# A change to a kernel

A Trainium2 kernel in raw Bass. Each change is traced through the code before it is run; then its result is given, and at the end why.

## The inputs

From the reference program:

~~~python
D_MODEL = 1024
BATCH = 1
SEQ = 512
DEPTH = 2
DEC_BATCH = 8
DEC_SEQ = 1
PAST_LEN = 1024
PAGE_SIZE = 128
N_PAGES = PAST_LEN // PAGE_SIZE
RG_WIDTH = D_MODEL
RG_BLOCKS = 8
RG_BLOCK_W = RG_WIDTH // RG_BLOCKS
RG_CONV_W = 4
RG_C = 8.0
GLA_HEADS = 4
GLA_DK = D_MODEL // (2 * GLA_HEADS)
GLA_DV = D_MODEL // GLA_HEADS
GLA_RANK = 16
GLA_TAU = 16.0
GLA_CHUNK = 64
NSA_HEADS = 16
NSA_KV_HEADS = 4
NSA_HPG = NSA_HEADS // NSA_KV_HEADS
NSA_DH = D_MODEL // NSA_HEADS
CMP_BLOCK = 32
CMP_STRIDE = 16
CMP_RATIO = CMP_BLOCK // CMP_STRIDE
SEL_BLOCK = 64
TOP_N = 16
WINDOW = 512
NSA_Q_BLOCK = 64
D_FF = ((8 * D_MODEL + 3 * 256 - 1) // (3 * 256)) * 256
KV_W = 2 * NSA_KV_HEADS * NSA_DH
IN_SIZES = (RG_WIDTH, RG_WIDTH,
            GLA_HEADS * GLA_DK, GLA_HEADS * GLA_DK, GLA_HEADS * GLA_DV, GLA_HEADS * GLA_DV, GLA_RANK,
            NSA_HEADS * NSA_DH, KV_W, KV_W, KV_W, 3 * NSA_HEADS,
            3 * D_MODEL)
D_IN = sum(IN_SIZES)
EPS = 1e-6
NEG = -1e30
~~~

The reference program's inputs, by name, type and shape:

~~~text
x_prompt: float32 [1, 512, 1024]
x_sample: float32 [8, 1, 1024]
cache_cmp_kv: float32 [2, 80, 128, 2, 4, 64]
cache_slc_kv: float32 [2, 80, 128, 2, 4, 64]
cache_win_kv: float32 [2, 8, 512, 2, 4, 64]
state_gla: float32 [2, 8, 4, 128, 256]
state_rglru: float32 [2, 8, 1024]
state_conv: float32 [2, 8, 3, 1024]
page_table: int32 [8, 8]
norm_mix_g: float32 [2, 1024]
w_in: float32 [2, 1024, 10816]
rg_conv_w: float32 [2, 4, 1024]
rg_conv_b: float32 [2, 1024]
rg_w_a: float32 [2, 8, 128, 128]
rg_b_a: float32 [2, 1024]
rg_w_x: float32 [2, 8, 128, 128]
rg_b_x: float32 [2, 1024]
rg_lambda: float32 [2, 1024]
gla_w_a: float32 [2, 16, 512]
gla_b_a: float32 [2, 512]
gla_norm_g: float32 [2, 256]
nsa_q_norm_g: float32 [2, 64]
nsa_k_norm_g: float32 [2, 3, 64]
nsa_phi_k: float32 [2, 32, 64, 64]
nsa_phi_v: float32 [2, 32, 64, 64]
nsa_cmp_pe: float32 [2, 2, 32, 64]
w_rg_out: float32 [2, 1024, 1024]
w_gla_out: float32 [2, 1024, 1024]
w_nsa_out: float32 [2, 1024, 1024]
w_out: float32 [2, 1024, 1024]
norm_ffn_g: float32 [2, 1024]
w_ffn_gate: float32 [2, 1024, 2816]
w_ffn_up: float32 [2, 1024, 2816]
w_ffn_down: float32 [2, 2816, 1024]
~~~

## The kernel

This version passes the check below. Parts that the changes do not touch are left out, as marked.

~~~python
import numpy as np
import concourse.bass as bass
from concourse import mybir
F32 = mybir.dt.float32
U8 = mybir.dt.uint8
I32 = mybir.dt.int32
U32 = mybir.dt.uint32
ALU = mybir.AluOpType
ACT = mybir.ActivationFunctionType
AX = mybir.AxisListType
P = 128
DM, T, NB, L = 1024, 512, 8, 2
TA = T + NB
KT = DM // P
NT = T // P
GH, DK, DV, RANK = 4, 128, 256, 16
NH, G, HPG, DH = 16, 4, 4, 64
KVW = 2 * G * DH
PAST, PAGE, WIN = 1024, 128, 512
NPG = PAST // PAGE
STR, SEL = 16, 64
# ... lines 22 to 30 left out
for _n, _w in (("rgy", DM), ("rgx", DM), ("gq", 512), ("gk", 512), ("gv", 1024), ("gr", 1024), ("ga", RANK),
               ("nq", DM), ("cmp", KVW), ("slc", KVW), ("win", KVW), ("gate", 3 * NH), ("merge", 3 * DM)):
    IN[_n] = _at
# ... lines 34 to 39 stand in the diff
               ("jj", 14), ("crow", 4), ("srow", 1), ("own8", 8), ("qsl", 8), ("nqsl", 8)):
    CC[_n] = (_at, _w)
    _at += _w
NCC = _at
# ... lines 44 to 84 left out
class Own:
    def __init__(self, eng, sem, count):
        self.eng, self.sem, self.count = eng, sem, count
    def tick(self, ins):
        ins.then_inc(self.sem, 1)
        self.count[0] += 1
        return self.count[0]
    def wait(self, n=None):
        self.eng.wait_ge(self.sem, self.count[0] if n is None else n)
    def __call__(self, ins):
        self.tick(ins)
        self.wait()
# ... lines 97 to 152 left out
NSLOT = 3
GAP = 64
GAW = GAP + RANK
def build(nc, A, O, C):
    sems = {}
    def sem(name):
        if name not in sems:
            sems[name] = nc.alloc_semaphore(name)
        return sems[name]
    def sb(name, shape, dt=F32):
        return nc.alloc_sbuf_tensor(name, shape, dt)
    con = sb("con", [P, NCC])
    lmask = sb("lmask", [P, 8 * P], U8)
    xT, hT, oaT, obT, ocT = (sb(n, [P, KT, TA]) for n in ("xT", "hT", "oaT", "obT", "ocT"))
    ring = sb("ring", [P, NSLOT, KT * 512])
    par = sb("par", [P, P])
# ... lines 169 to 177 left out
    ARENA = 15728
    arena = sb("arena", [P, ARENA])
    pair = [nc.alloc_psum_tensor(f"pair{i}", [P, 2, 512], F32) for i in range(4)]
    bank = [pair[i // 2][:, i % 2, :] for i in range(8)]
# ... lines 182 to 184 left out
    def both(i):
        return pair[i][:, :, 0:HA]
    def two(ap):
        return ap.rearrange("p (a b) -> p a b", a=2)
# ... lines 189 to 191 left out
    ident, ones, blk = c("ident"), c("ones"), c("blk")
# ... lines 193 to 195 left out
        def take(self, *dims):
            n = int(np.prod(dims))
            assert self.at + n <= self.end, (self.at, n, self.end)
            v = self.flat[:, self.at:self.at + n]
            self.at += n
            if len(dims) == 2:
                v = v.rearrange("p (a b) -> p a b", a=dims[0])
            if len(dims) == 3:
                v = v.rearrange("p (a b c) -> p a b c", a=dims[0], b=dims[1])
            if len(dims) == 4:
                v = v.rearrange("p (a b c d) -> p a b c d", a=dims[0], b=dims[1], c=dims[2])
            return v
    def flat(t):
# ... lines 209 to 214 stand in the diff
    def pieces(name):
        if name == "ga":
            return 2
        return 4 if name.startswith("mo") and name.endswith("2") else 2 * KT if name.startswith("nq") else 1
    def slab_view(name):
        _, _, rt, _, w = SLABS[name]
        i = names.index(name)
# ... lines 222 to 228 stand in the diff
            key = (n, int(d[0]), int(d[1]), 1)
        elif n == "gv":
            key = (n, int(d), NT)
        elif n in ("slc", "win", "cmp"):
# ... lines 233 to 239 left out
        elif n in ("fg", "fu"):
# ... lines 241 to 244 left out
    def load_slab(eng, name, l):
        t, r0, rt, c0, w = SLABS[name]
# ... lines 247 to 249 left out
        got = sem(f"slab_in{i % NSLOT}")
        src = A[t][l][r0 * P:(r0 + rt) * P, c0:c0 + w]
# ... lines 252 to 254 left out
        if name == "ga":
            for at, col, n in ((0, IN["gate"], GAP), (GAP, IN["ga"], RANK)):
                eng.dma_start(slab_view(name)[:, :, at:at + n], A[t][l][:, col:col + n].rearrange("(k p) n -> p k n", p=P)
                              ).then_inc(got, 16)
            return
        if name.startswith("nq"):
            for k in range(KT):
                v = src[k * P:(k + 1) * P].rearrange("p (a h c) -> p a h c", a=2, h=HPG)
                d = slab_view(name)[:, k, :].rearrange("p (h a c) -> p a h c", a=2, h=HPG)
                for a in range(2):
                    eng.dma_start(d[:, a], v[:, a]).then_inc(got, 16)
            return
        v = src.rearrange("(gp a h d) n -> gp a d h n", gp=2, a=2, h=HPG)
        for gp in range(2):
            for a in range(2):
                eng.dma_start(slab_view(name)[a * DH:(a + 1) * DH, gp * 4:gp * 4 + 4, :],
                              v[gp, a]).then_inc(got, 16)
# ... lines 272 to 278 stand in the diff
        i = TI[key] - 2
        if key[0] == "fd":
            i = TI[("fd", 0)] - 1 if key[1] < 4 else TI[key] - 4
        if i < 0:
            return
        for e in ("act", "dve"):
            if key[0] == "fd" or TILES[i][1] == e:
# ... lines 286 to 300 stand in the diff
        big = pair[proj_pair(key)][:, 0, :]
        rows = P if tt < NT else NB
# ... lines 303 to 320 left out
    STEPS = MERGE_STEPS + WO_STEPS + FFN_STEPS + DOWN_STEPS
    N_WO, N_FFN = len(MERGE_STEPS), len(MERGE_STEPS) + len(WO_STEPS)
    NTH = {key: q for q, key in enumerate(STEPS)}
# ... lines 324 to 336 left out
    def sums_done(q, name):
        return sem("st_sums"), SUMS_BEFORE[q] + sums_of(q).index(name) + 1
# ... lines 339 to 364 left out
    def product(pe, q, prod, wsum, inputs, made=None):
# ... lines 366 to 389 left out
    def weight_sums(dve, q, wsum):
# ... lines 391 to 394 left out
        done = sem("st_weights")
# ... lines 396 to 402 left out
        at = SETS.index(name)
        before = 4 * at + (MADE_MERGED["T4"] - 4 if at > SETS.index("wo") else 0)
        return sem("st_inputs"), before + (MADE_MERGED if name == "wo" else MADE_X)[t]
    def input_sums(dve, name, inputs):
        x, xsum = inputs[name]
        n, done = input_made(name, "T3")[1] - 1, sem("st_inputs")
# ... lines 409 to 419 left out
    def merged_second(dve, i, inputs):
        x, xsum = inputs["wo"]
        done, n = input_made("wo", "T1")
# ... lines 423 to 452 left out
    def added_sums(dve, q, t, u1, u2, u5):
        c_, done = quarters_of(t), sem("st_sums")
# ... lines 455 to 472 left out
    def open_slab(pe, name):
        s, v = slab_ready(name)
        pe.wait_ge(s, v)
        return slab_view(name)
# ... lines 477 to 479 left out
        return ap.unsqueeze(1).to_broadcast([ap.shape[0], n, ap.shape[1]])
    xr = arena[:, 0:5 * DM].rearrange("p (t n) -> p t n", t=5)
# ... lines 482 to 491 stand in the diff
                for b2 in range(2):
                    src = A["page_table"][2 * ct + b2].unsqueeze(1).to_broadcast([NPG, 8]).unsqueeze(2)
                    sp.dma_start(pg_in[b2 * 64:b2 * 64 + 64, ct:ct + 1], src,
# ... lines 495 to 527 stand in the diff
    def spread_roots_pe(pe, tag):
        pe.wait_ge(*normed(tag, "ms", 2))
        for tt, n in TOKENS:
            last = pe.matmul(bank[ROOT_PAIR[tag] * 2 + tt // NT][:, tt % NT * P:tt % NT * P + n], rstd[0:n, 1, tt:tt + 1].to_broadcast([n, P]),
                             ident[0:n, 0:n], start=True, stop=True)
        last.then_inc(sem("norm_sum"), 1)
    def square_tile(act, tag, k):
        if k >= 2:
            act.wait_ge(*normed(tag, "sum", max(k - 2, 1)))
        act.activation(tag_sq[tag][k % 2], xT[:, k, :], ACT.Square).then_inc(sem("norm_sq"), 1)
    def add_square(dve, tag, k, ms):
        dve.wait_ge(*normed(tag, "sq", k + 1))
        if k >= 2:
            dve.wait_ge(*normed(tag, "sum", k - 1))
        dve.tensor_tensor(ms, tag_sq[tag][0] if k == 1 else ms, tag_sq[tag][k % 2], ALU.add
                          ).then_inc(sem("norm_sum"), 1)
# ... lines 544 to 546 left out
    def norm_root(act, tag):
        act.wait_ge(*normed(tag, "ms", 1))
        for ap in token_columns(rstd[:, 0, :]):
            last = act.activation(ap, ap, ACT.Sqrt)
            if ap.shape[0] == P:
# ... lines 552 to 569 stand in the diff
    tag_sq = {}
    OCF, OBF = flat(ocT), flat(obT)
    GATE_AT = ARENA - NT * 3 * NH
    GATES = arena[:, GATE_AT:ARENA].rearrange("p (t n) -> p t n", t=NT)
    for l in range(L):
        for cnt in own_counts.values():
            cnt[0] = 0
        sp0 = Space(arena[:, :])
        prow = sp0.take(P)
        strow = sp0.take(DM)
        Mb = sp0.take(KT, TA)
        XP = [sp0.take(3 + TA) for _ in range(2)]
        XS = [sp0.take(NB, 4) for _ in range(2)]
        XC = [sp0.take(TA) for _ in range(2)]
        TR = [sp0.take(TA) for _ in range(2)]
# ... lines 585 to 592 stand in the diff
        states = sp0.take(KT, 36)
        def conv_w(j, n):
            k = PR["cw"] + 8 * j + n
            return par[:, k:k + 1]
        def pcol(name, n):
            return par[:, PR[name] + n:PR[name] + n + 1]
        PAR_IN = 16 * 17
        with nc.Block() as block:
            @block.sync
            def _(sp):
                def rows(r, src):
                    sp.dma_start(prow[r:r + src.shape[0], 0:src.shape[1]], src).then_inc(sem("par_in"), 16)
                def as_rows(v):
# ... lines 606 to 615 left out
                for a in range(2):
                    sp.dma_start(prow[PR["qn"]:PR["qn"] + 1, a * DH:(a + 1) * DH],
                                 A["nsa_q_norm_g"][l].unsqueeze(0)).then_inc(sem("par_in"), 16)
                    sp.dma_start(prow[PR["kn"]:PR["kn"] + 1, a * DH:(a + 1) * DH],
                                 A["nsa_k_norm_g"][l][0:1, :]).then_inc(sem("par_in"), 16)
                sp.dma_start(strow[0:24, :], A["state_conv"][l].rearrange("b j n -> (b j) n")).then_inc(sem("par_in"), 16)
                sp.dma_start(strow[24:32, :], A["state_rglru"][l]).then_inc(sem("par_in"), 16)
                for r in range(2):
                    sp.dma_start(kgain[:, r, :], A["nsa_k_norm_g"][l][r + 1].unsqueeze(0).to_broadcast([P, DH])
                                 ).then_inc(sem("par_in"), 16)
                loads_of_phase(sp, 0, l)
                sp.wait_ge(sem("rg_out"), 1)
                sp.dma_start(O["p_rglru"][l], strow[0:1, :]).then_inc(sem("rows_out"), 16)
                sp.dma_start(O["s_rglru"][l], strow[1:9, :]).then_inc(sem("rows_out"), 16)
                sp.dma_start(O["p_conv"][l][0], strow[9:12, :]).then_inc(sem("rows_out"), 16)
                sp.dma_start(O["s_conv"][l].rearrange("b j n -> (b j) n"), strow[12:36, :]).then_inc(sem("rows_out"), 16)
# ... lines 632 to 652 stand in the diff
                                             XC[n % 2][:, half * HA:(half + 1) * HA], start=True, stop=True)
# ... lines 654 to 668 stand in the diff
                for k in range(KT):
# ... lines 670 to 682 stand in the diff
                own(act.activation(pk[:, 1, :], pk[:, 0, :], ACT.Exp, scale=-1.0))
# ... lines 684 to 691 stand in the diff
                    act.wait_ge(sem("rg_gate"), n + 1)
                    act.wait_ge(sem("sp_done"), 1)
                    if n >= 2:
                        act.wait_ge(sem("rg_v"), n - 1)
                    for j, (dst, b) in enumerate(((TR, 4), (TX, 5))):
                        act.activation(two(dst[n % 2]), both(2 + j), ACT.Tanh, scale=0.5,
                                       bias=pk[:, b, n:n + 1]).then_inc(sem("rg_tanh"), 1)
# ... lines 699 to 718 stand in the diff
                    act.activation(VB[:, n, :], VB[:, n, :], ACT.Sqrt).then_inc(sem("rg_sqrt"), 1)
                for n in range(5, KT):
                    gelu(n)
                act.wait_ge(sem("rg_rows"), 1)
                own.tick(act.activation(strow[0:36, 0:512], bank[6][0:36, :], ACT.Copy))
                act.activation(strow[0:36, 512:1024], bank[7][0:36, :], ACT.Copy).then_inc(sem("rg_out"), 1)
# ... lines 725 to 739 stand in the diff
                own(dve.tensor_scalar(pk[:, 3, :], pk[:, 3, :], TINY, None, ALU.max))
                own(dve.reciprocal(pk[:, 3, :], pk[:, 3, :]))
                own(dve.tensor_tensor(pk[:, 2, :], pk[:, 2, :], pk[:, 3, :], ALU.mult))
                own(dve.tensor_tensor(pk[:, 2, :], pk[:, 2, :], pk[:, 4, :], ALU.add))
                own(dve.tensor_tensor(pk[:, 2, :], pk[:, 2, :], pk[:, 1, :], ALU.mult))
                own(dve.tensor_scalar(pk[:, 5, :], lam, -1.0, 0.0, ALU.mult, ALU.max))
                own(dve.tensor_tensor(pk[:, 2, :], pk[:, 2, :], pk[:, 5, :], ALU.add))
                own(dve.tensor_scalar(pk[:, 3, :], pk[:, 2, :], 4.0, None, ALU.mult))
                own(dve.tensor_scalar(pk[:, 6, :], pk[:, 2, :], -4.0, None, ALU.mult))
# ... lines 749 to 756 stand in the diff
                    dve.wait_ge(sem("proj_read_act"), n + 1)
                    if n >= 2:
                        dve.wait_ge(sem("rg_gate"), n - 1)
# ... lines 760 to 767 left out
                    own.tick(dve.tensor_copy(states[:, n, 9:12], xp[:, T:T + 3]))
                    dve.tensor_copy(states[:, n, 12:36].rearrange("p (b j) -> p b j", b=NB),
# ... lines 770 to 779 stand in the diff
                        scale(n - 2)
                    conv(n)
                scale(6)
                scale(7)
                for n in range(KT):
# ... lines 785 to 791 left out
                    dve.wait_ge(sem("proj_read_act"), KT + n + 1)
# ... lines 793 to 810 left out
        oc1.at = 0
# ... lines 812 to 828 left out
        with nc.Block() as block:
# ... lines 830 to 849 left out
            def _(pool):
                for h in range(GH):
                    pool.wait_ge(sem("gl_s"), h + 1)
                    pool.dma_start(O["p_gla"][l][0, h], ST[:, NT - 1, :]).then_inc(sem("pgla_out"), 16)
                pool.wait_ge(sem("pgla_out"), 16 * GH)
            @block.tensor
            def _(pe):
# ... lines 857 to 859 left out
                pe.wait_ge(sem("proj_read_act"), 2 * KT + 1)
# ... lines 861 to 881 left out
                pe.wait_ge(sem("proj_read_act"), act_before(("gr", 0)))
# ... lines 883 to 897 left out
                def scores(h, i):
# ... lines 899 to 906 left out
                    for c_ in range(NT):
                        cs = slice(c_ * P, (c_ + 1) * P)
                        last = pe.matmul(bank[4 + v % 2][:, cs], kk[:, cs], qq[:, cs], start=True, stop=True)
                    last.then_inc(sem("gl_a"), 1)
                def turn_keys(h):
                    pe.wait_ge(sem("gl_kk"), h + 1)
                    pe.wait_ge(sem("gates_set"), 2)
                    for c_ in range(NT):
                        cs = slice(c_ * P, (c_ + 1) * P)
# ... lines 916 to 919 left out
                    pe.wait_ge(sem("proj_read_act"), act_before(("gr", 2 * h)) + 1)
# ... lines 921 to 925 left out
                def outputs(h):
                    pe.wait_ge(sem("gl_s"), h + 1)
                    pe.wait_ge(sem("gl_cp"), (h + 1) * (NLV + 1))
                    pe.wait_ge(sem("proj_read_act"), act_before(("gr", 2 * h + 1)) + 1)
                    for vh in range(2):
                        for c_ in range(NT):
                            cs = slice(c_ * P, (c_ + 1) * P)
# ... lines 933 to 976 left out
            def _(act):
# ... lines 978 to 980 left out
                    act.activation(two(dst), both(proj_pair(key)), fn, scale=scale).then_inc(sem("proj_read_act"), 1)
# ... lines 982 to 985 left out
                               ).then_inc(sem("proj_read_act"), 1)
# ... lines 987 to 1003 left out
                for i in range(2):
                    for tt in range(NT + 1):
# ... lines 1006 to 1010 left out
                        else:
                            for j in range(4):
                                r0 = 32 * (2 * i + j // 2)
                                last = act.activation(GVS[r0:r0 + NB, (j % 2) * P:(j % 2 + 1) * P],
                                                      big[32 * j:32 * j + NB, 0:P], ACT.Copy)
                        last.then_inc(sem("proj_read_act"), 1)
# ... lines 1017 to 1042 left out
                    act.wait_ge(sem("proj_read_act"), act_before(("gr", 2 * h + 1)) + 1)
# ... lines 1044 to 1068 left out
            def _(dve):
# ... lines 1070 to 1151 left out
                def roots(h):
                    dve.wait_ge(sem("gl_ort"), h + 1)
                    dve.reciprocal(RS[:, 1, :], RS[:, 0, :]).then_inc(sem("gl_oms"), 1)
                def normed(h):
                    dve.wait_ge(sem("gl_osum"), 2 * h + 2)
                    for vh in range(2):
                        own(dve.scalar_tensor_tensor(OSQ[vh], OSQ[vh], par[:, PR["gno"] + vh:PR["gno"] + vh + 1],
                                                     bank[7], ALU.mult, ALU.mult))
# ... lines 1160 to 1203 left out
        sp2.at = keep1
# ... lines 1205 to 1208 left out
        with nc.Block() as block:
            @block.sync
            def _(sp):
                for b in range(NB):
                    sp.wait_ge(sem("gs_s"), 2 * b + 2)
                    sp.dma_start(O["s_gla"][l][b].rearrange("h d v -> d h v"), STATE[b]
                                 ).then_inc(sem("sgla_out"), 16)
# ... lines 1216 to 1241 left out
            def _(act):
                own = Own(act, sem("act_own"), own_counts["act"])
                own(act.activation(QZ.rearrange("p h (a n) -> p (h a) n", n=P), rep(ones, GH * NB * 32 // P), ACT.Copy,
                                   scale=0.0))
                act.activation(QZ[:, :, 0:NB * 32:33], GQ[:, :, T:TA], ACT.Copy).then_inc(sem("gs_q"), 1)
# ... lines 1247 to 1273 left out
        R = [sp3.take(4, 512) for _ in range(2)]
# ... lines 1275 to 1293 left out
        CT = [sp3.take(512) for _ in range(3)]
# ... lines 1295 to 1321 left out
                                         ).then_inc(sem("par_in"), 16)
                sp.dma_start(PER[0:32, :], A["nsa_cmp_pe"][l].rearrange("k (r s a) d -> (k r s) (a d)", r=2, a=2)
                             ).then_inc(sem("par_in"), 16)
# ... lines 1325 to 1333 left out
                                sp.wait_ge(sem("proj_read_act"), sum(
                                    1 for k, e in TILES[:TI[("cmp", tt)] + 1] if e == "act"))
                                sp.dma_start(O["p_cmp_kv"][l][0, tt * P:(tt + 1) * P].rearrange(
                                    "t k g d -> t (k g d)"), CR[tt]).then_inc(sem("rows_out"), 16)
                            sp.wait_ge(sem("proj_read_act"), sum(
                                1 for k, e in TILES[:TI[("cmp", NT)] + 1] if e == "act"))
# ... lines 1340 to 1379 left out
                pe.wait_ge(sem("par_in"), PAR_IN + 16 * 9)
# ... lines 1381 to 1414 left out
                pe.wait_ge(sem("proj_read_act"), sum(1 for k, e in TILES[:TI[("cmp", NT)] + 1] if e == "act"))
# ... lines 1416 to 1458 left out
                    last.then_inc(sem("proj_read_act"), 1)
# ... lines 1460 to 1548 left out
        sp4.at = keep3
# ... lines 1550 to 1565 left out
            def _(sp):
                loads_of_phase(sp, 3, l)
# ... lines 1568 to 1708 left out
        sp5.at = keep4
# ... lines 1710 to 1743 left out
            def _(sp):
                sp.dma_start(O["s_win_kv"][l][:, 0:WIN - 1].rearrange("b w k g d -> b (w k g d)"),
                             A["cache_win_kv"][l][:, 1:WIN].rearrange("b w k g d -> b (w k g d)")
                             ).then_inc(sem("win_moved"), 16)
# ... lines 1748 to 1940 left out
            def _(pool):
                for g in range(NGR):
                    i, gp, br, pp = groups[g]
                    if br == 0:
                        continue
                    n = (i + 1) * P
                    pool.wait_ge(sem("sa_r"), g + 1)
                    for u in range(4):
                        k = (4 * (2 * gp + u % 2) + 2 * pp + u // 2) * 3 + br
                        s = SC[:, g % NSL, u, 0:n]
                        pool.tensor_scalar(s, s, stat[:, g % NSL, 4 + u:5 + u], GATES[:, i, k:k + 1], ALU.mult, ALU.mult
                                           ).then_inc(sem("sa_p"), 1)
# ... lines 1953 to 1956 left out
        UR = [sp6.take(4, 256) for _ in range(4)]
        UR += [free_slot[:, i * 1024:(i + 1) * 1024].rearrange("p (a n) -> p a n", a=4) for i in range(4)]
        NUR = len(UR)
# ... lines 1960 to 1977 left out
        SPQ = [(f"s0_in{i}", 16) for i in range(4)] + [("sgla_out", 16 * NB), ("rows_out", 16 * (NT + 7))]
# ... lines 1979 to 2001 left out
        with nc.Block() as block:
            @block.sync
            def _(sp):
                for n in range(NKU + NVU):
# ... lines 2006 to 2009 left out
                    got, u = sem(SPQ[n % NUR][0]), UR[n % NUR]
# ... lines 2011 to 2167 left out
            def _(dve):
                own = Own(dve, sem("dve_own"), own_counts["dve"])
                own(dve.memset(QBD, 0.0))
                for u in range(2):
                    for gp in range(2):
                        for a in range(2):
                            c0 = NH * u + gp * 8 + a * 4
# ... lines 2175 to 2307 left out
        with nc.Block() as block:
            @block.sync
            def _(sp):
                loads_of_phase(sp, 4, l)
            @block.tensor
            def _(pe):
                for q in range(len(MERGE_STEPS)):
                    open_slab(pe, step_slab(q))
                    for prod in ORDER:
                        product(pe, q, prod, wsum, inputs)
                pe.wait_ge(sem("proj_read_dve"), dve_reads(("mo", 0, 2, 1)))
                for q in range(N_WO, N_FFN):
                    open_slab(pe, step_slab(q))
                    product(pe, q, "P1", wsum, inputs)
                    pe.wait_ge(sem("proj_read_dve"), dve_reads(MERGE_STEPS[-1]))
                    for prod in ORDER[1:]:
                        product(pe, q, prod, wsum, inputs)
                norm_pe(pe, "ffn", ms8)
# ... lines 2326 to 2334 left out
                        act.activation(gate, gate, ACT.Sigmoid).then_inc(sem("proj_read_act"), 1)
# ... lines 2336 to 2341 left out
                            square_tile(act, "ffn", 2 * (q - 1 - N_WO) + k)
                act.wait_ge(*sums_done(N_FFN - 1, "C21"))
                for k in range(2):
                    square_tile(act, "ffn", KT - 2 + k)
            @block.vector
            def _(dve):
# ... lines 2348 to 2367 left out
                        dve.wait_ge(sem("proj_read_act"), act_reads(("mg", hf, br, i)))
# ... lines 2369 to 2386 left out
                for k in range(KT - 2, KT):
                    add_square(dve, "ffn", k, ms8)
        with nc.Block() as block:
# ... lines 2390 to 2395 stand in the diff
                for q in range(N_FFN, len(STEPS)):
                    n, *k = STEPS[q]
                    open_slab(pe, step_slab(q))
                    if q == N_FFN:
                        product(pe, q, "P1", wsum, inputs, made="ffn")
                        pe.wait_ge(*normed("ffn", "h", KT))
                    else:
                        if n == "fd":
                            pe.wait_ge(sem("proj_read_dve"), dve_reads(("fu", min(k[1] // 2 + 4, FT // 2) - 1)))
                        product(pe, q, "P1", wsum, inputs)
                    for prod in ORDER[1:]:
                        product(pe, q, prod, wsum, inputs)
            @block.scalar
            def _(act):
                norm_root(act, "ffn")
                for q in range(N_FFN, len(STEPS)):
                    n, *k = STEPS[q]
                    if n == "fg":
# ... lines 2414 to 2416 left out
                        act.wait_ge(*sums_done(q, "C21"))
                        act.activation(GATE, GATE, ACT.Silu).then_inc(sem("proj_read_act"), 1)
                    elif n == "fu":
                        keep_first(act, q, FA[:, 2 * k[0], 0:HA])
# ... lines 2421 to 2426 stand in the diff
                norm_mean(dve, own, "ffn")
                weight_sums(dve, N_FFN, wsum)
                norm_dve(dve, own, "ffn", "ffn")
                dve.wait_ge(*normed("ffn", "h", KT))
                input_sums(dve, "hf", inputs)
                for q in range(N_FFN, len(STEPS)):
# ... lines 2433 to 2437 left out
                    elif n == "fu":
                        i, up = k[0], FA[:, 2 * k[0]:2 * k[0] + 2, :]
                        stored_sums(dve, q, up)
                        dve.wait_ge(sem("proj_read_act"), act_reads(("fg", i)))
                        dve.tensor_tensor(up, up, GATE, ALU.mult).then_inc(sem("proj_read_dve"), 1)
                        if i in (3, 7, FT // 2 - 1):
                            dve.wait_ge(sem("proj_read_dve"), dve_reads(("fu", i)))
                            input_sums(dve, {3: "f0", 7: "f8"}.get(i, "f16"), inputs)
# ... lines 2446 to 2451 stand in the diff
                sp.wait_ge(sem("win_moved"), 16)
        nums = sorted(s.num for s in sems.values())
        assert nums == list(range(nums[0], nums[-1] + 1)), nums
        nc.gpsimd.dma_reset()
        nc.gpsimd.sem_clear(range(nums[0], nums[-1] + 1))
        nc.all_engine_barrier()
    yr = arena[:, 0:5 * DM].rearrange("p (t n) -> p t n", t=5)
    y_turned, y_copied, y_out = sem("io_turned"), sem("io_copied"), sem("io_moved")
    with nc.Block() as block:
        @block.tensor
        def _(pe):
            for tt in range(NT + 1):
                if tt >= 4:
                    pe.wait_ge(y_copied, tt - 3)
                n = P if tt < NT else NB
                for k in range(KT):
                    last = pe.transpose(bank[2 * (tt % 4) + k // 4][0:n, (k % 4) * P:(k % 4 + 1) * P],
                                        xT[:, k, tt * P:tt * P + n], ident)
                last.then_inc(y_turned, 1)
        @block.vector
        def _(dve):
            for tt in range(NT + 1):
                n = P if tt < NT else NB
                dve.wait_ge(y_turned, tt + 1)
                dve.tensor_copy(yr[0:n, tt, :].rearrange("p (a b) -> p a b", a=2), pair[tt % 4][0:n, :, :]
                                ).then_inc(y_copied, 1)
        @block.sync
        def _(sp):
            for tt in range(NT + 1):
                sp.wait_ge(y_copied, tt + 1)
                dst = O["y_prompt"][0, tt * P:(tt + 1) * P, :] if tt < NT else O["y_sample"][:, 0, :]
                sp.dma_start(dst, yr[0:(P if tt < NT else NB), tt, :]).then_inc(y_out, 16)
            sp.wait_ge(y_out, 16 * (NT + 1))
# ... lines 2485 to 2494 left out
def kernel(**inputs):
# ... lines 2496 to 2500 left out
    con, lmask = constants()
# ... lines 2502 to 2513 left out
~~~

## The check

Each version is built for the chip and then run in the instruction-level simulator with its race detector on. The run must end, and the outputs must be finite and agree with the reference within bounds. A version can fail by a data race, a semaphore race, a deadlock, NaN or inf, wrong values, a read of memory that it has not written, or a refusal by the build. The simulator fills memory that was never written with NaN and refuses most reads of bytes that still belong to an earlier tile.

## Change 1, to the kernel above

~~~diff
--- before.py
+++ after.py
@@ -34,6 +34,7 @@
     _at += _w
 PR = {"mix": 0, "ffn": 8, "cw": 16, "cb": 48, "ba": 56, "bx": 64, "lam": 72, "gba": 80, "gno": 84, "qn": 86, "kn": 87}
 NPR = 88
+MIXG = NPR
 CC, _at = {}, 0
 for _n, _w in (("ident", 128), ("ones", 128), ("blk", 128), ("grp", 128), ("bsel", 8), ("nsl", 16), ("nslr", 1),
                ("dist", 896), ("drow", PAST), ("dcmp", NT * NCP), ("mcmp", NT * NCP), ("dcs", NCS), ("c2s", 14),
@@ -209,6 +210,8 @@
         return t[:, :, :].rearrange("p a b -> p (a b)")
     SLABS, MARKS = slabs_of_layer()
     names = list(SLABS)
+    FIRST = names[0]
+    assert len(names) % NSLOT == 0
     TILES = tiles_of_layer()
     TI = {k: i for i, (k, _) in enumerate(TILES)}
     own_counts = {"act": [0], "dve": [0], "pool": [0]}
@@ -222,7 +225,7 @@
         return ring[:, i % NSLOT, 0:rt * w].rearrange("p (k n) -> p k n", k=rt)
     def slab_ready(name):
         i = names.index(name)
-        return sem(f"slab_in{i % NSLOT}"), 16 * sum(pieces(n) for n in names[i % NSLOT:i + 1:NSLOT])
+        return sem(f"slab_in{i % NSLOT}"), 16 * sum(pieces(n) for n in names[i % NSLOT:i + 1:NSLOT] if n != FIRST)
     def slab_used(name):
         n, d = name.rstrip("0123456789"), name[len(name.rstrip("0123456789")):]
         if n in ("mg", "mo"):
@@ -272,7 +275,12 @@
     def loads_of_phase(eng, ph, l):
         ahead = [0] + [min(m + {1: 1, 3: 2}.get(j, NSLOT), len(names)) for j, m in enumerate(MARKS)]
         for n in names[ahead[ph]:ahead[ph + 1]]:
-            load_slab(eng, n, l)
+            if n != FIRST:
+                load_slab(eng, n, l)
+    def load_first(eng, l, done):
+        t, r0, rt, c0, w = SLABS[FIRST]
+        src = A[t][l][r0 * P:(r0 + rt) * P, c0:c0 + w]
+        eng.dma_start(slab_view(FIRST), src.rearrange("(k p) n -> p k n", p=P)).then_inc(done, 16)
     def proj_pair(key):
         return key[1] % 4 if key[0] == "fd" else TI[key] % 2
     def wait_proj_bank(pe, key):
@@ -286,15 +294,17 @@
                 pe.wait_ge(sem(f"proj_read_{e}"), sum(1 for _, x in TILES[:i + 1] if x == e))
     def wait_proj(eng, key):
         eng.wait_ge(sem("proj_done"), TI[key] + 1)
-    def proj_T(pe, key, lhs, rhs, nk=KT, m=P, made=None):
+    def proj_T(pe, key, lhs, rhs, nk=KT, m=P, made=None, between=None):
         wait_proj_bank(pe, key)
         o = proj_pair(key)
         for half in range(2):
             for k in range(nk):
-                if made and half == 0:
-                    pe.wait_ge(sem(made), k + 1)
+                if made and half == 0 and made[1] + k > 0:
+                    pe.wait_ge(sem(made[0]), made[1] + k)
                 last = pe.matmul(pair[o][0:m, half, 0:HA], lhs(k), rhs[:, k, half * HA:(half + 1) * HA],
                                  start=(k == 0), stop=(k == nk - 1))
+            if between and half == 0:
+                between()
         last.then_inc(sem("proj_done"), 1)
     def proj_rows(pe, key, tt, slab, w):
         wait_proj_bank(pe, key)
@@ -482,10 +492,22 @@
     lmask_in = arena[:, 5 * DM:6 * DM].bitcast(I32)
     pg_in = arena[:, 6 * DM:6 * DM + NB // 2 + NB * NPG].bitcast(I32)
     page_rows = NB // 2
+    gain_rows = arena[:, 8 * DM:8 * DM + P]
+    EARLY_SQ, EARLY_XG = 4, 6
+    def with_gain(eng, l, k):
+        return eng.tensor_scalar(ocT[:, k, :], xT[:, k, :], par[:, MIXG + KT * l + k:MIXG + KT * l + k + 1], None, ALU.mult)
     with nc.Block() as block:
         @block.sync
         def _(sp):
-            sp.dma_start(con[:, :], C["con"]).then_inc(sem("io_moved"), 16)
+            got = sem("x_in")
+            sp.dma_start(con[:, 0:P], C["con"][:, 0:P]).then_inc(got, 16)
+            sp.dma_start(gain_rows[0:L * KT, :], A["norm_mix_g"].rearrange("l (a n) -> (l a) n", n=P)).then_inc(got, 16)
+            sp.dma_start(xr[0:NB, NT, :], A["x_sample"][:, 0, :]).then_inc(got, 16)
+            for half in range(2):
+                cs = slice(half * 512, half * 512 + 512)
+                sp.dma_start(xr[:, 0:NT, cs], A["x_prompt"][0][:, cs].rearrange("(t p) n -> p t n", p=P)).then_inc(got, 16)
+            load_first(sp, 0, sem("io_moved"))
+            sp.dma_start(con[:, P:], C["con"][:, P:]).then_inc(sem("io_moved"), 16)
             sp.dma_start(lmask_in, C["lmask"]).then_inc(sem("io_moved"), 16)
             sp.dma_start(pages[:, :], A["page_table"].rearrange("(a b) t -> a (b t)", a=1)).then_inc(sem("io_moved"), 16)
             for ct in range(NB // 2):
@@ -495,33 +517,53 @@
                                  allow_slow_non_contiguous=True).then_inc(sem("pages_in"), 16)
             sp.dma_start(pg_in[:, NB // 2:], A["page_table"].rearrange("(a b) t -> a (b t)", a=1)
                          .to_broadcast([P, NB * NPG])).then_inc(sem("pages_in"), 16)
-            sp.dma_start(xr[:, 0:NT, :], A["x_prompt"][0].rearrange("(t p) n -> p t n", p=P)).then_inc(sem("io_moved"), 16)
-            sp.dma_start(xr[0:NB, NT, :], A["x_sample"][:, 0, :]).then_inc(sem("io_moved"), 16)
+            sp.wait_ge(sem("io_moved"), 64)
         @block.tensor
         def _(pe):
-            pe.wait_ge(sem("io_moved"), 80)
+            pe.wait_ge(sem("x_in"), 64)
+            pe.transpose(bank[7][:, 0:L * KT], gain_rows[0:L * KT, :], ident[0:L * KT, 0:L * KT]).then_inc(sem("io_turned"), 1)
             for k in range(KT):
-                if k >= 4:
-                    pe.wait_ge(sem("io_copied"), k - 3)
+                if k == 4:
+                    pe.wait_ge(sem("x_in"), 80)
+                if k >= 3:
+                    pe.wait_ge(sem("io_copied"), k - 2)
                 for tt in range(NT):
                     pe.transpose(bank[k % 4][:, tt * P:(tt + 1) * P], xr[:, tt, k * P:(k + 1) * P], ident)
                 pe.transpose(bank[4 + k % 4][:, 0:NB], xr[0:NB, NT, k * P:(k + 1) * P],
                              ident[0:NB, 0:NB]).then_inc(sem("io_turned"), 1)
+        @block.scalar
+        def _(act):
+            for k in range(EARLY_SQ):
+                act.wait_ge(sem("io_copied"), k + 2)
+                act.activation(hT[:, k, :], xT[:, k, :], ACT.Square).then_inc(sem("io_sq"), 1)
+        @block.gpsimd
+        def _(pool):
+            for k in range(EARLY_XG):
+                pool.wait_ge(sem("io_copied"), k + 2)
+                with_gain(pool, 0, k)
         @block.vector
         def _(dve):
+            own = Own(dve, sem("io_sum"), [0])
+            dve.wait_ge(sem("io_turned"), 1)
+            dve.tensor_copy(par[:, MIXG:MIXG + L * KT], bank[7][:, 0:L * KT]).then_inc(sem("io_copied"), 1)
             for k in range(KT):
-                dve.wait_ge(sem("io_turned"), k + 1)
+                dve.wait_ge(sem("io_turned"), k + 2)
                 dve.tensor_copy(xT[:, k, 0:T], bank[k % 4][:, :])
                 dve.tensor_copy(xT[:, k, T:TA], bank[4 + k % 4][:, 0:NB]).then_inc(sem("io_copied"), 1)
+            for k in range(1, EARLY_SQ):
+                dve.wait_ge(sem("io_sq"), k + 1)
+                own(dve.tensor_tensor(hT[:, 0, :], hT[:, 0, :], hT[:, k, :], ALU.add))
+            dve.wait_ge(sem("io_moved"), 64)
             dve.tensor_copy(lmask[:, :], lmask_in)
             dve.wait_ge(sem("pages_in"), 16 * (NB + 1))
             dve.tensor_copy(pg_rows[:, :], pg_in)
     ROOT_PAIR = {"mix": 2, "ffn": 0}
-    PER_NORM = {"sum": KT + 1, "sq": KT, "ms": 2, "rt": 2, "h": KT}
+    PER_NORM = {"sum": 3, "sq": KT - EARLY_SQ, "ms": 2, "rt": 2, "h": KT}
+    ADDED_UP = {"mix": 1, "ffn": KT - 1}
     def normed(tag, what, n):
         return sem(f"norm_{what}"), n + (PER_NORM[what] if tag == "ffn" else 0)
     def norm_pe(pe, tag, ms):
-        pe.wait_ge(*normed(tag, "sum", KT - 1))
+        pe.wait_ge(*normed(tag, "sum", ADDED_UP[tag]))
         for tt, n in TOKENS:
             last = pe.matmul(bank[6][0:n, tt:tt + 1], ms[:, tt * P:tt * P + n], ones[:, 0:1], start=True, stop=True)
         last.then_inc(sem("norm_sum"), 1)
@@ -552,18 +594,20 @@
                 last.then_inc(sem("norm_rt"), 1)
         last.then_inc(sem("norm_rt"), 1)
     def norm_mean(dve, own, tag):
-        dve.wait_ge(*normed(tag, "sum", KT))
+        dve.wait_ge(*normed(tag, "sum", ADDED_UP[tag] + 1))
         m, b = token_columns(rstd[:, 0, :]), token_columns(bank[6])
         own.tick(dve.tensor_scalar(m[0], b[0], 1.0 / DM, EPS, ALU.mult, ALU.add))
         own.wait()
         dve.tensor_scalar(m[1], b[1], 1.0 / DM, EPS, ALU.mult, ALU.add).then_inc(sem("norm_ms"), 1)
-    def norm_dve(dve, own, tag, gain):
+    def norm_roots(dve, own, tag):
         dve.wait_ge(*normed(tag, "rt", 2))
         m, r = token_columns(rstd[:, 0, :]), token_columns(rstd[:, 1, :])
         own(dve.reciprocal(r[0], m[0]))
         dve.reciprocal(r[1], m[1]).then_inc(sem("norm_ms"), 1)
-        dve.wait_ge(*normed(tag, "sum", KT + 1))
-        both_banks = pair[ROOT_PAIR[tag]].rearrange("p a n -> p (a n)")[:, 0:TA]
+        dve.wait_ge(*normed(tag, "sum", ADDED_UP[tag] + 2))
+        return pair[ROOT_PAIR[tag]].rearrange("p a n -> p (a n)")[:, 0:TA]
+    def norm_dve(dve, own, tag, gain):
+        both_banks = norm_roots(dve, own, tag)
         for k in range(KT):
             dve.scalar_tensor_tensor(hT[:, k, :], xT[:, k, :], par[:, PR[gain] + k:PR[gain] + k + 1], both_banks,
                                      ALU.mult, ALU.mult).then_inc(sem("norm_h"), 1)
@@ -585,8 +629,7 @@
         TX = [sp0.take(TA) for _ in range(2)]
         DN = [sp0.take(TA) for _ in range(2)]
         h0T = sp0.take(KT, 32)
-        tag_sq["mix"] = [sp0.take(TA) for _ in range(2)]
-        ms0 = sp0.take(TA)
+        ms0 = hT[:, 0, :]
         pk = sp0.take(8, KT)
         gw = sp0.take(2, 8, P)
         AC, VB = ocT, obT
@@ -632,21 +675,18 @@
                 sp.wait_ge(sem("rows_out"), 64)
             @block.tensor
             def _(pe):
-                norm_pe(pe, "mix", ms0)
-                pe.wait_ge(sem("par_in"), PAR_IN)
-                pe.transpose(bank[7][:, 0:NPR], prow[0:NPR, :], ident[0:NPR, 0:NPR])
-                for k in range(KT):
-                    last = pe.transpose(bank[7][:, 128 + 32 * k:160 + 32 * k], strow[0:32, k * P:(k + 1) * P],
-                                        ident[0:32, 0:32])
-                last.then_inc(sem("par_turned"), 1)
-                spread_roots_pe(pe, "mix")
+                def turn_parameters():
+                    pe.wait_ge(sem("par_in"), PAR_IN)
+                    pe.transpose(bank[7][:, 0:NPR], prow[0:NPR, :], ident[0:NPR, 0:NPR])
+                    for k in range(KT):
+                        last = pe.transpose(bank[7][:, 128 + 32 * k:160 + 32 * k], strow[0:32, k * P:(k + 1) * P],
+                                            ident[0:32, 0:32])
+                    last.then_inc(sem("par_turned"), 1)
                 def gates(n):
                     pe.wait_ge(sem("gw_in"), 32)
                     pe.wait_ge(sem("conv"), n + 1)
                     if n >= 1:
                         pe.wait_ge(sem("rg_tanh"), 2 * n)
-                    else:
-                        pe.wait_ge(sem("norm_h"), 1)
                     for j in range(2):
                         for half in range(2):
                             last = pe.matmul(pair[2 + j][:, half, 0:HA], gw[:, j, n, :],
@@ -654,15 +694,23 @@
                     last.then_inc(sem("rg_gate"), 1)
                 for nm in ("rgx", "rgy"):
                     for i in range(2):
-                        w = open_slab(pe, f"{nm}{i}")
+                        w = slab_view(FIRST) if (nm, i) == ("rgx", 0) else open_slab(pe, f"{nm}{i}")
                         for m in range(4):
                             n = 4 * i + m
-                            proj_T(pe, (nm, n), lambda k: w[:, k, m * P:(m + 1) * P], hT,
-                                   made="norm_h" if nm == "rgx" and n == 0 else None)
-                            if nm == "rgx" and n >= 2:
-                                gates(n - 2)
-                            if nm == "rgy" and n < 2:
-                                gates(6 + n)
+                            def column(k):
+                                return w[:, k, m * P:(m + 1) * P]
+                            if nm == "rgx" and n == 0:
+                                proj_T(pe, (nm, n), column, ocT, made=("xg_made", 1 - EARLY_XG))
+                                norm_pe(pe, "mix", ms0)
+                            elif nm == "rgx" and n == 1:
+                                proj_T(pe, (nm, n), column, ocT, between=lambda: spread_roots_pe(pe, "mix"))
+                                turn_parameters()
+                            else:
+                                proj_T(pe, (nm, n), column, hT, made=("norm_h", 1) if nm == "rgx" and n == 2 else None)
+                            if nm == "rgx" and n >= 3:
+                                gates(n - 3)
+                            if nm == "rgy" and n < 3:
+                                gates(5 + n)
                 ga, gk = open_slab(pe, "ga"), open_slab(pe, "gk")
                 proj_T(pe, ("ga", 0), lambda k: ga[:, k, :], hT, m=GAW)
                 pe.wait_ge(sem("rg_states"), KT)
@@ -670,13 +718,17 @@
                     last = pe.transpose(bank[6 + k // 4][0:36, (k % 4) * P:(k % 4 + 1) * P], states[:, k, :], ident)
                 last.then_inc(sem("rg_rows"), 1)
                 proj_T(pe, ("gk", 0), lambda k: gk[:, k, 0:P], hT)
+            @block.gpsimd
+            def _(pool):
+                for k in range(EARLY_XG, KT):
+                    with_gain(pool, l, k).then_inc(sem("xg_made"), 1)
             @block.scalar
             def _(act):
                 own = Own(act, sem("act_own"), own_counts["act"])
+                for k in range(EARLY_SQ, KT):
+                    act.activation(hT[:, k, :], xT[:, k, :], ACT.Square).then_inc(sem("norm_sq"), 1)
                 act.dma_start(gw[:, 0, :, :], A["rg_w_a"][l].rearrange("n c d -> c n d")).then_inc(sem("gw_in"), 16)
                 act.dma_start(gw[:, 1, :, :], A["rg_w_x"][l].rearrange("n c d -> c n d")).then_inc(sem("gw_in"), 16)
-                for k in range(KT):
-                    square_tile(act, "mix", k)
                 norm_root(act, "mix")
                 act.wait_ge(sem("par_set"), 1)
                 own(act.activation(pk[:, 0, :], par[:, PR["lam"]:PR["lam"] + 8], ACT.Abs))
@@ -684,8 +736,8 @@
                 act.activation(pk[:, 2, :], pk[:, 1, :], ACT.Ln, bias=1.0).then_inc(sem("sp_ln"), 1)
                 def evac_x(n):
                     wait_proj(act, ("rgx", n))
-                    if n >= 2:
-                        act.wait_ge(sem("conv"), n - 1)
+                    act.wait_ge(sem("proj_read_act"), n)
+                    act.wait_ge(sem("conv"), n - 1)
                     act.activation(two(XP[n % 2][:, 3:3 + TA]), both(proj_pair(("rgx", n))),
                                    ACT.Copy).then_inc(sem("proj_read_act"), 1)
                 def gate_tanh(n):
@@ -699,20 +751,23 @@
                     act.wait_ge(sem("rg_tanh"), 2 * n + 2)
                     own.tick(act.activation(DN[n % 2], TR[n % 2], ACT.Tanh, scale=pk[:, 3, n:n + 1],
                                             bias=pk[:, 3, n:n + 1]))
-                    act.activation(AC[:, n, :], TR[n % 2], ACT.Exp, scale=pk[:, 6, n:n + 1],
-                                   bias=pk[:, 6, n:n + 1]).then_inc(sem("rg_a"), 1)
-                for n in range(KT):
+                    own(act.activation(AC[:, n, :], TR[n % 2], ACT.Exp, scale=pk[:, 6, n:n + 1],
+                                       bias=pk[:, 6, n:n + 1]))
+                    act.activation(TR[n % 2], AC[:, n, :], ACT.Square).then_inc(sem("rg_a"), 1)
+                for n in range(2, KT):
                     evac_x(n)
-                    if n >= 2:
-                        gate_tanh(n - 2)
-                gate_tanh(6)
+                    if n >= 3:
+                        gate_tanh(n - 3)
+                gate_tanh(5)
                 def gelu(n):
                     wait_proj(act, ("rgy", n))
                     act.activation(two(oaT[:, n, :]), both(proj_pair(("rgy", n))),
                                    ACT.Gelu_apprx_tanh).then_inc(sem("proj_read_act"), 1)
                 gelu(0)
+                gate_tanh(6)
+                gelu(1)
                 gate_tanh(7)
-                for n in range(1, 5):
+                for n in range(2, 5):
                     gelu(n)
                 for n in range(KT):
                     act.wait_ge(sem("rg_v"), n + 1)
@@ -725,15 +780,29 @@
             @block.vector
             def _(dve):
                 own = Own(dve, sem("dve_own"), own_counts["dve"])
-                for k in range(1, KT):
-                    add_square(dve, "mix", k, ms0)
+                for k in range(EARLY_SQ, KT):
+                    dve.wait_ge(sem("norm_sq"), k - EARLY_SQ + 1)
+                    last = dve.tensor_tensor(ms0, ms0, hT[:, k, :], ALU.add)
+                    if k < KT - 1:
+                        own(last)
+                last.then_inc(sem("norm_sum"), 1)
+                for i in range(2):
+                    own(dve.memset(XP[i][:, 0:3], 0.0))
                 norm_mean(dve, own, "mix")
+                roots = norm_roots(dve, own, "mix")
+                def evac_rooted(n):
+                    wait_proj(dve, ("rgx", n))
+                    dve.tensor_tensor(two(XP[n][:, 3:3 + TA]), both(proj_pair(("rgx", n))), two(roots), ALU.mult
+                                      ).then_inc(sem("proj_read_act"), 1)
+                evac_rooted(0)
+                for k in range(KT):
+                    dve.tensor_tensor(hT[:, k, :], ocT[:, k, :], roots, ALU.mult).then_inc(sem("norm_h"), 1)
+                evac_rooted(1)
                 dve.wait_ge(sem("par_turned"), 1)
                 dve.tensor_copy(par[:, 0:NPR], bank[7][:, 0:NPR]).then_inc(sem("par_set"), 1)
                 dve.wait_ge(sem("par_set"), 1)
                 own(dve.tensor_copy(h0T, bank[7][:, 128:384].rearrange("p (k r) -> p k r", k=KT)))
                 lam = par[:, PR["lam"]:PR["lam"] + 8]
-                norm_dve(dve, own, "mix", "mix")
                 dve.wait_ge(sem("sp_ln"), 1)
                 own(dve.tensor_scalar(pk[:, 3, :], pk[:, 1, :], 1.0, 1.0, ALU.add, ALU.subtract))
                 own(dve.tensor_scalar(pk[:, 4, :], pk[:, 3, :], 0.0, None, ALU.is_equal))
@@ -749,8 +818,6 @@
                 own(dve.tensor_scalar(pk[:, 4, :], par[:, PR["ba"]:PR["ba"] + 8], 0.5, None, ALU.mult))
                 dve.tensor_scalar(pk[:, 5, :], par[:, PR["bx"]:PR["bx"] + 8], 0.5, None,
                                   ALU.mult).then_inc(sem("sp_done"), 1)
-                for i in range(2):
-                    own(dve.memset(XP[i][:, 0:3], 0.0))
                 def conv(n):
                     xp, xs, xc = XP[n % 2], XS[n % 2], XC[n % 2]
                     own.tick(dve.tensor_copy(xs[:, :, 0:3], h0T[:, n, 0:24].rearrange("p (b j) -> p b j", b=NB)))
@@ -770,10 +837,8 @@
                                     xs[:, :, 1:4]).then_inc(sem("conv"), 1)
                 def scale(n):
                     dve.wait_ge(sem("rg_a"), n + 1)
-                    own(dve.scalar_tensor_tensor(Mb[:, n, :], TX[n % 2], 1.0, XC[n % 2], ALU.add, ALU.mult))
-                    own(dve.tensor_scalar(TX[n % 2], DN[n % 2], 1.0, None, ALU.add))
-                    own(dve.reciprocal(TX[n % 2], TX[n % 2]))
-                    dve.scalar_tensor_tensor(VB[:, n, :], DN[n % 2], 2.0, TX[n % 2], ALU.mult,
+                    own.tick(dve.scalar_tensor_tensor(Mb[:, n, :], TX[n % 2], 1.0, XC[n % 2], ALU.add, ALU.mult))
+                    dve.scalar_tensor_tensor(VB[:, n, :], TR[n % 2], 1.0, DN[n % 2], ALU.add,
                                              ALU.mult).then_inc(sem("rg_v"), 1)
                 for n in range(KT):
                     if n >= 2:
@@ -2390,6 +2455,19 @@
             @block.sync
             def _(sp):
                 loads_of_phase(sp, 5, l)
+                if l + 1 < L:
+                    slot_sem, landed = slab_ready(names[-NSLOT])
+                    sp.wait_ge(*slab_used(names[-NSLOT]))
+                    load_first(sp, l + 1, slot_sem)
+                    sp.wait_ge(slot_sem, landed + 16)
+            @block.gpsimd
+            def _(pool):
+                if l + 1 < L:
+                    wait_proj(pool, ("fd", 1, 8, 1))
+                    for k in range(EARLY_XG):
+                        if k in (0, 4):
+                            pool.wait_ge(*sums_done(NTH["fd", k // 4, 16, 1 - k // 4], "C21"))
+                        with_gain(pool, l + 1, k)
             @block.tensor
             def _(pe):
                 spread_roots_pe(pe, "ffn")
@@ -2421,6 +2499,10 @@
                     else:
                         act.wait_ge(*sums_done(q - 1, "U2" if q > NTH["fd", 0, 0, 0] else "C21"))
                         keep_first(act, q, KEPT[0])
+                        if q == NTH["fd", 1, 0, 1] and l + 1 < L:
+                            act.wait_ge(*sums_done(NTH["fd", 0, 16, 1], "C21"))
+                            for k_ in range(EARLY_SQ):
+                                act.activation(hT[:, k_, :], xT[:, k_, :], ACT.Square).then_inc(sem("norm_sq"), 1)
             @block.vector
             def _(dve):
                 own = Own(dve, sem("dve_own"), own_counts["dve"])
@@ -2446,6 +2528,10 @@
                     else:
                         j = 4 * k[0] + 2 * k[2]
                         added_sums(dve, q, xT[:, j:j + 2, :], *KEPT)
+                        if q == NTH["fd", 1, 8, 0] and l + 1 < L:
+                            for k_ in range(1, EARLY_SQ):
+                                dve.wait_ge(sem("norm_sq"), PER_NORM["sq"] + KT + k_ + 1)
+                                own(dve.tensor_tensor(hT[:, 0, :], hT[:, 0, :], hT[:, k_, :], ALU.add))
         with nc.Block() as block:
             @block.sync
             def _(sp):
~~~

### Trace

1. Hunks in order.
 - `MIXG`: 16 new columns of `par`, 88 to 103.
 - `FIRST`, `slab_ready`, `loads_of_phase`, `load_first`: ring slot 0, semaphores `slab_in0` and `io_moved`.
 - `proj_T`: `made` becomes a pair, and `between` is added.
 - First block: `x_in` (five DMAs), `io_moved` (four), `io_copied`, `io_turned`, `io_sq`, `io_sum`; banks 0 to 7; `hT` 0..3 and `ocT` 0..5 written early.
 - Norm: `PER_NORM`, `ADDED_UP`, `norm_roots`; `ms0` becomes `hT[:, 0, :]`.
 - Phase 0: PE order, pool `xg_made`, ACT squares and gate order, DVE `evac_rooted`, new formula for `VB`.
 - Phase 5: prefetch of the next layer's first slab, gains, squares and sums.

2. First block, DMAs. On `x_in` SP issues `con[:, 0:P]`, `gain_rows`, the `x_sample` rows, half 0 and half 1, each `.then_inc(got, 16)`, with no wait between them. The full total is 80. PE runs `pe.wait_ge(sem("x_in"), 64)`, then transposes `gain_rows` with `ident` and, for k = 0..3, half 0 of `xr`; only at `k == 4` does it wait for 80. Does 64 mean that the first four have landed?
 All five can be in flight at once. The Trainium skill (DMA: Bandwidth & Descriptors) states that engines post their +1s independently, that HWDGE posts 16 − k at once for a DMA on k engines, and that completion is not FIFO per issuing engine. `x_sample` has 8 partitions, so k is at most 8 and it posts at least 8 immediately. Half 1 has 128 partitions and posts sixteen +1s as its engines finish. Take con, gains and x_sample at 48, half 0 at 12 and half 1 at 4: the sum is 64 while parts of half 0 are missing. No other wait stands between half 0 and `pe.transpose(bank[k % 4]..., xr...)`. The wait can be met by different increments. This is a finding.

3. The other waits on grouped DMAs. `io_moved`: slab, con rest, lmask and pages make 4 × 16 = 64, and both waits ask for all 64. `pages_in` asks for 16·9, which is 8 + 1 DMAs, all of them. `par_in` is also awaited at its whole phase total, since its seventeen DMAs fit `PAR_IN = 16 * 17`. So `x_in` is the only printed new wait for part of an in-flight group.

4. First block, banks. The gain transpose uses bank 7, and `io_turned` becomes 1. k = 3 is the next writer of bank 7 and waits `io_copied` 1, the copy into `par`. k = 4 waits 2 (tile 0 copied, banks 0 and 4 free); k = 7 waits 5 (tile 3 copied). ACT and pool wait k + 2, which is tile k's increment. `par` is 128 wide and column 103 fits; the later copy covers 0..87 only. `gain_rows` begins at 8·DM, above `pg_in`, which ends at 6·DM + 68. Nothing is wrong here.

5. Norm counts. Mix: the DVE adds end at `norm_sum` 1, the mean matmul at 2, the spread at 3; `PER_NORM["sum"]` is 3. Squares: tiles 4..7 give `norm_sq` 4, and ffn adds 8. The next layer's early squares are 13..16, and DVE waits 4 + 8 + k_ + 1, which is 14 for k_ = 1. Every count agrees.

6. Phase 0 on PE. `made=("xg_made", -5)` waits only at k = 6 (1) and k = 7 (2), matching pool's two increments. Projection 0, mean, projection 1 half 0, spread into pair 2, half 1, parameters. DVE needs the spread, then `proj_done` 1; PE for rgx2 needs `proj_read_act` 1 and `norm_h`. No cycle. `hT[:, 0]` is overwritten only after `norm_sum` 2, so the mean matmul has read it.

7. `evac_rooted` in full: `dve.tensor_tensor(two(XP[n]...), both(proj_pair(("rgx", n))), two(roots), ALU.mult)`. `both` is a slice of a `pair`, hence PSUM; `roots` is `pair[2]`, hence PSUM. Are two PSUM tensor inputs legal? The Trainium skill (PSUM) says at most one: trn2 reads the second as zeros and reports no error. On the chip `XP[0]` and `XP[1]` would then hold zeros for rgx columns 0 and 1, which would be wrong values. Whether the build refuses it or the simulator models the zeros is not shown. This is a second finding, met after step 2. The `hT` products take one PSUM input and are legal.

8. Phase 0, middle trips. `evac_x(2)` waits `proj_read_act` 2, so DVE's increments come before ACT's. `evac_x(4)` waits `conv` 3; `conv(2)` follows `scale(0)`, which needs `gate_tanh(0)`, issued after `evac_x(3)`. `gates(5)`, `gates(6)` and `gates(7)` follow rgy 0, 1 and 2; `gelu(0)` releases the pair for rgy2. No deadlock. `gates(0)` overwrites pair 2 after `conv` 1, which DVE posts after its last read of `roots`.

9. Formula. With u = 4c(t+1), a² = e^(−2u) and (1 + a²)·tanh u = 1 − a², the same as 2·tanh u/(1 + tanh u). `own` stands between writing `AC` and its square. `TR` is reused only after `rg_v`.

10. Phase 5. The slot of `names[-NSLOT]` is slot 0 because the length divides by 3. SP waits `slab_used`, loads, and waits `landed + 16`, alone on that semaphore. `xT` tiles 0..3 are waited through ("fd", 0, 16, 1) and tiles 4, 5 through ("fd", 1, 16, 0). What `ocT` holds in this phase stands in lines left out, so the early pool writes are not judged beyond their wait on ("fd", 1, 8, 1).

11. Weighing. The partial wait on `x_in` is met first, at the opening instruction of PE, and its unsoundness follows from the printed lines. If the checker took one queue's DMAs as finishing in order, it would escape there; the two-PSUM operand of step 7 would come next, as wrong values or a refusal. The forecast is a semaphore race at `pe.wait_ge(sem("x_in"), 64)`.

Verdict before the run: it fails with a semaphore race (chance of passing: 30 in 100).

### Result

The version was refused by the build.

~~~text
AssertionError: tensor_tensor: in0 and in1 cannot both be in PSUM; an instruction reads at most one non-scalar input from PSUM (copy one to SBUF first)
  line 2597, in kernel: build(nc, args, outs, consts)
  line 780, in build: @block.vector
  line 797, in _: evac_rooted(0)
  line 795, in evac_rooted: dve.tensor_tensor(two(XP[n][:, 3:3 + TA]), both(proj_pair(("rgx", n))), two(roots), ALU.mult
~~~

## Trying a fix

Step 7 found this: the message's in0 and in1 are `both(...)` and `two(roots)` in `evac_rooted(0)`. A copy of `roots` in `Mb[:, 0, :]` serves both calls. Step 2's `x_in` race is mended too; the four new semaphore names are folded into existing ones, since of the 256 on the core some are reserved.

~~~diff
--- before.py
+++ after.py
@@ -500,5 +500,5 @@
         @block.sync
         def _(sp):
-            got = sem("x_in")
+            got = sem("io_moved")
             sp.dma_start(con[:, 0:P], C["con"][:, 0:P]).then_inc(got, 16)
             sp.dma_start(gain_rows[0:L * KT, :], A["norm_mix_g"].rearrange("l (a n) -> (l a) n", n=P)).then_inc(got, 16)
@@ -506,9 +506,11 @@
             for half in range(2):
                 cs = slice(half * 512, half * 512 + 512)
+                if half == 1:
+                    sp.wait_ge(got, 64)
                 sp.dma_start(xr[:, 0:NT, cs], A["x_prompt"][0][:, cs].rearrange("(t p) n -> p t n", p=P)).then_inc(got, 16)
-            load_first(sp, 0, sem("io_moved"))
-            sp.dma_start(con[:, P:], C["con"][:, P:]).then_inc(sem("io_moved"), 16)
-            sp.dma_start(lmask_in, C["lmask"]).then_inc(sem("io_moved"), 16)
-            sp.dma_start(pages[:, :], A["page_table"].rearrange("(a b) t -> a (b t)", a=1)).then_inc(sem("io_moved"), 16)
+            load_first(sp, 0, sem("pages_in"))
+            sp.dma_start(con[:, P:], C["con"][:, P:]).then_inc(sem("pages_in"), 16)
+            sp.dma_start(lmask_in, C["lmask"]).then_inc(sem("pages_in"), 16)
+            sp.dma_start(pages[:, :], A["page_table"].rearrange("(a b) t -> a (b t)", a=1)).then_inc(sem("pages_in"), 16)
             for ct in range(NB // 2):
                 for b2 in range(2):
@@ -518,12 +520,12 @@
             sp.dma_start(pg_in[:, NB // 2:], A["page_table"].rearrange("(a b) t -> a (b t)", a=1)
                          .to_broadcast([P, NB * NPG])).then_inc(sem("pages_in"), 16)
-            sp.wait_ge(sem("io_moved"), 64)
+            sp.wait_ge(sem("pages_in"), 16 * (NB + 5))
         @block.tensor
         def _(pe):
-            pe.wait_ge(sem("x_in"), 64)
+            pe.wait_ge(sem("io_moved"), 64)
             pe.transpose(bank[7][:, 0:L * KT], gain_rows[0:L * KT, :], ident[0:L * KT, 0:L * KT]).then_inc(sem("io_turned"), 1)
             for k in range(KT):
                 if k == 4:
-                    pe.wait_ge(sem("x_in"), 80)
+                    pe.wait_ge(sem("io_moved"), 80)
                 if k >= 3:
                     pe.wait_ge(sem("io_copied"), k - 2)
@@ -536,5 +538,5 @@
             for k in range(EARLY_SQ):
                 act.wait_ge(sem("io_copied"), k + 2)
-                act.activation(hT[:, k, :], xT[:, k, :], ACT.Square).then_inc(sem("io_sq"), 1)
+                act.activation(hT[:, k, :], xT[:, k, :], ACT.Square).then_inc(sem("sp_ln"), 1)
         @block.gpsimd
         def _(pool):
@@ -544,5 +546,5 @@
         @block.vector
         def _(dve):
-            own = Own(dve, sem("io_sum"), [0])
+            own = Own(dve, sem("io_copied"), [KT + 1])
             dve.wait_ge(sem("io_turned"), 1)
             dve.tensor_copy(par[:, MIXG:MIXG + L * KT], bank[7][:, 0:L * KT]).then_inc(sem("io_copied"), 1)
@@ -552,9 +554,8 @@
                 dve.tensor_copy(xT[:, k, T:TA], bank[4 + k % 4][:, 0:NB]).then_inc(sem("io_copied"), 1)
             for k in range(1, EARLY_SQ):
-                dve.wait_ge(sem("io_sq"), k + 1)
+                dve.wait_ge(sem("sp_ln"), k + 1)
                 own(dve.tensor_tensor(hT[:, 0, :], hT[:, 0, :], hT[:, k, :], ALU.add))
-            dve.wait_ge(sem("io_moved"), 64)
+            dve.wait_ge(sem("pages_in"), 16 * (NB + 5))
             dve.tensor_copy(lmask[:, :], lmask_in)
-            dve.wait_ge(sem("pages_in"), 16 * (NB + 1))
             dve.tensor_copy(pg_rows[:, :], pg_in)
     ROOT_PAIR = {"mix": 2, "ffn": 0}
@@ -701,5 +702,6 @@
                                 return w[:, k, m * P:(m + 1) * P]
                             if nm == "rgx" and n == 0:
-                                proj_T(pe, (nm, n), column, ocT, made=("xg_made", 1 - EARLY_XG))
+                                proj_T(pe, (nm, n), column, ocT,
+                                       made=("io_turned", 1 - EARLY_XG + (KT + 1 if l == 0 else 0)))
                                 norm_pe(pe, "mix", ms0)
                             elif nm == "rgx" and n == 1:
@@ -722,5 +724,5 @@
             def _(pool):
                 for k in range(EARLY_XG, KT):
-                    with_gain(pool, l, k).then_inc(sem("xg_made"), 1)
+                    with_gain(pool, l, k).then_inc(sem("io_turned"), 1)
             @block.scalar
             def _(act):
@@ -791,7 +793,8 @@
                 norm_mean(dve, own, "mix")
                 roots = norm_roots(dve, own, "mix")
+                own(dve.tensor_copy(Mb[:, 0, :], roots))
                 def evac_rooted(n):
                     wait_proj(dve, ("rgx", n))
-                    dve.tensor_tensor(two(XP[n][:, 3:3 + TA]), both(proj_pair(("rgx", n))), two(roots), ALU.mult
+                    dve.tensor_tensor(two(XP[n][:, 3:3 + TA]), both(proj_pair(("rgx", n))), two(Mb[:, 0, :]), ALU.mult
                                       ).then_inc(sem("proj_read_act"), 1)
                 evac_rooted(0)
@@ -804,5 +807,5 @@
                 own(dve.tensor_copy(h0T, bank[7][:, 128:384].rearrange("p (k r) -> p k r", k=KT)))
                 lam = par[:, PR["lam"]:PR["lam"] + 8]
-                dve.wait_ge(sem("sp_ln"), 1)
+                dve.wait_ge(sem("sp_ln"), 1 + (EARLY_SQ if l == 0 else 0))
                 own(dve.tensor_scalar(pk[:, 3, :], pk[:, 1, :], 1.0, 1.0, ALU.add, ALU.subtract))
                 own(dve.tensor_scalar(pk[:, 4, :], pk[:, 3, :], 0.0, None, ALU.is_equal))
~~~

Each evacuation reads one PSUM and one SBUF tensor, and `scale(0)` overwrites `Mb` only after both. Half 1 is issued after SP's wait for 64, so its increments follow those that PE counts. `pages_in` totals 13 DMAs, 208. Layer 0 starts with `io_turned` at 9 and `sp_ln` at 4; the clear zeroes both for layer 1. The risks are a left-out wait on a shared name and a hidden race in phase 5. Chance of passing: 72 in 100.

The patched version failed with a data race.

~~~text
RaceCondition: Single-core race (core 0)
WRITE(arena) without proper synchronization with prior op READ(arena) which is DVE instruction #83, but this WRITE is only synchronized with DVE instructions through #82.
Prior Instruction I-918 : DVE TensorScalarPtr wait:S[rg_a]>=1 out=[dt.float32@arena_set+1152:[[15728, 128], [1, 520]]] in=[dt.float32@arena_set+8502:[[15728, 128], [1, 520]], 1, dt.float32@arena_set+6422:[[15728, 128], [1, 520]]] op0=AluOpType.add reverse0=False op1=AluOpType.mult reverse1=False apply_transpose=False is_tensor_scalar_addr=False is_scalar_tensor_tensor=True is_tensor_tensor_scan=False negate_second_output=False  update:S[dve_own]++1
[cut]
~~~

### A second try, on top of the first

The first try's fault, the double PSUM read, is gone; one that it hid now shows. DVE #83 writes 1152, `Mb[:, 0, :]`, after `rg_a` 1 and bumps `dve_own`: it is the first product of `scale(0)`, whose input at 6422 is `XC[0]`. Change 1 turned its `own(...)` into `own.tick(...)` and dropped the waiting calls behind it. `rg_a` vouches only for DVE work up to `conv(1)`, since ACT issues `gate_tanh(0)` after `evac_x(3)`, which waits for `conv` 2; that matches #82. The racing write is cut, but is likely the first one into `XC[0]` in `conv(2)`, in left-out lines. A repair can make DVE wait for #83 before `conv(2)`. Restoring `own` on that product does so for every `scale(n)`.

~~~diff
--- before.py
+++ after.py
@@ -841,5 +841,5 @@
                 def scale(n):
                     dve.wait_ge(sem("rg_a"), n + 1)
-                    own.tick(dve.scalar_tensor_tensor(Mb[:, n, :], TX[n % 2], 1.0, XC[n % 2], ALU.add, ALU.mult))
+                    own(dve.scalar_tensor_tensor(Mb[:, n, :], TX[n % 2], 1.0, XC[n % 2], ALU.add, ALU.mult))
                     dve.scalar_tensor_tensor(VB[:, n, :], TR[n % 2], 1.0, DN[n % 2], ALU.add,
                                              ALU.mult).then_inc(sem("rg_v"), 1)
~~~

DVE now waits on `dve_own` for the product that reads `XC[n % 2]` before it goes on to `VB` and the next `conv`, so no later DVE write can overtake the read. The awaited increment is DVE's own earlier one, so no cycle forms, and no count changes. The `VB` product reads only `TR` and `DN`, which ACT overwrites after `rg_v`. What remains is the early work of phase 5, not yet reached, whose use of `ocT` rests on left-out lines. Chance of passing: 73 in 100.

The patched version passed the check.

The run confirms that the build takes the patched version and that no race is left for the checker; it was not run on a chip. The patch cures the faults for the check. It gives up overlap: SP now waits for 64 before it issues half 1. The racing write was a guess at left-out lines. No run tested the regrouped semaphores alone, or showed that folding all four names was needed.

## Why change 1 failed

The rule of the first fault stands in the message and in the Trainium skill (PSUM): a VectorE instruction may take at most one tensor input from PSUM. Before the change `norm_dve` read `xT`, in SBUF, beside `both_banks`.

The second fault was in `scale(n)`, and the trace did not see it. On DVE the check asks for a wait or an explicit drain between one instruction's read and a later instruction's write of the same bytes; program order alone does not satisfy it. Before the change three `own(...)` calls in `scale(n)` each waited on `dve_own`, so the read of `XC[n % 2]` was complete before the next `conv`. The change removed two of them and left the third as a tick, and the last product increments `rg_v`, on which DVE does not wait in these lines. The tick on `dve_own` orders nothing until DVE waits for it. Which write raced is inferred, since the message is cut and most of `conv` is left out.

On a chip. The build refuses this version, so no program exists and nothing reaches a chip.

The trace in hindsight. Step 7 found the exact line and both PSUM operands, but left it open whether the build refuses them. Step 11 then put the semaphore wait first because it is "met first, at the opening instruction of PE". That compares moments in a run, while this operand check belongs to building the instruction, before any run. The check's own text names "a refusal by the build", and the stated PSUM limit was enough to rank it first.

The count in step 2 stands: 48 + 12 + 4 is 64 with half 0 incomplete. No run shows whether the checker would report it. The patched version does not have this fault: SP waits for 64 on `io_moved` before it issues half 1, so half 1's increments are ordered after those that PE's wait for 64 counts.

Step 9 checked the new formula and the reuse of `TR`, but not the call that became `own.tick` in the same hunk. Asking there which wait still covers the read of `XC` would have found the second fault.

To carry over. When a change multiplies two values in one VectorE instruction, trace each tensor operand through helper returns to its allocation. If both lie in PSUM, rank a refusal by the build above faults that need a run to appear. When a change turns `own` into `own.tick` or drops an `own`, list the bytes which that instruction reads and writes, and find the wait that still covers it before the next write of any of them and before the next read of those it writes.
